# A change to a kernel

A Trainium2 kernel in raw Bass. Each change is traced through the code before it is run; then its result is given, and at the end why.

## The inputs

From the reference program:

~~~python
D_MODEL = 1024
BATCH = 1
SEQ = 256
DEPTH = 2
DEC_BATCH = 8
DEC_SEQ = 1
PAST_LEN = 2048
PAGE_SIZE = 128
RWKV_HEADS = 8
RWKV_HEAD_DIM = 64
RWKV_WIDTH = RWKV_HEADS * RWKV_HEAD_DIM
DECAY_LORA = 64
ICLR_LORA = 64
GATE_LORA = 128
GN_EPS = 64e-5
MLA_HEADS = 8
QK_NOPE_DIM = 64
QK_ROPE_DIM = 32
V_HEAD_DIM = 64
MLA_WIDTH = MLA_HEADS * V_HEAD_DIM
Q_LORA = 256
KV_LORA = 128
ROPE_THETA = 10000.0
MLA_SCALE = (QK_NOPE_DIM + QK_ROPE_DIM) ** -0.5
Q_BLOCK = 128
RWKV_PROJ = 3 * RWKV_WIDTH + DECAY_LORA + ICLR_LORA + GATE_LORA
MLA_PROJ = Q_LORA + KV_LORA + QK_ROPE_DIM
IN_PROJ = RWKV_PROJ + MLA_PROJ
MIX_WIDTH = RWKV_WIDTH + MLA_WIDTH
N_MEM = 256
MEM_HEADS = 4
MEM_HEAD_DIM = D_MODEL // MEM_HEADS
D_FF = 2816
RMS_EPS = 1e-6
kernel_name = 'hymba_rwkv7_mla_macaron_step'
~~~

The reference program's inputs, by name, type and shape:

~~~text
x_prompt: float32 [1, 256, 1024]
x_sample: float32 [8, 1, 1024]
cache_ckv: float32 [2, 160, 128, 128]
cache_krope: float32 [2, 160, 128, 32]
state_wkv: float32 [2, 8, 8, 64, 64]
state_shift: float32 [2, 8, 1792]
cache_mem_k: float32 [2, 8, 256, 4, 256]
cache_mem_v: float32 [2, 8, 256, 4, 256]
page_table: int32 [8, 16]
mem_prompt: float32 [1, 256, 1024]
norm_ffn1: float32 [2, 1024]
ffn1_w_gate: float32 [2, 1024, 2816]
ffn1_w_up: float32 [2, 1024, 2816]
ffn1_w_down: float32 [2, 2816, 1024]
norm_mix: float32 [2, 1024]
w_in: float32 [2, 1024, 2208]
shift_mu: float32 [2, 1792]
rwkv_w0: float32 [2, 512]
rwkv_w_up: float32 [2, 64, 512]
rwkv_a0: float32 [2, 512]
rwkv_a_up: float32 [2, 64, 512]
rwkv_g_up: float32 [2, 128, 512]
rwkv_k_k: float32 [2, 512]
rwkv_k_a: float32 [2, 512]
rwkv_r_k: float32 [2, 8, 64]
rwkv_gn_w: float32 [2, 512]
rwkv_gn_b: float32 [2, 512]
mla_q_norm: float32 [2, 256]
mla_w_uq: float32 [2, 256, 768]
mla_kv_norm: float32 [2, 128]
mla_w_uk: float32 [2, 128, 8, 64]
mla_w_uv: float32 [2, 128, 8, 64]
w_out: float32 [2, 1024, 1024]
norm_cross: float32 [2, 1024]
norm_mem: float32 [2, 1024]
mem_w_q: float32 [2, 1024, 1024]
mem_w_k: float32 [2, 1024, 1024]
mem_w_v: float32 [2, 1024, 1024]
mem_w_o: float32 [2, 1024, 1024]
norm_ffn2: float32 [2, 1024]
ffn2_w_gate: float32 [2, 1024, 2816]
ffn2_w_up: float32 [2, 1024, 2816]
ffn2_w_down: float32 [2, 2816, 1024]
norm_final: float32 [1024]
~~~

## The kernel

This version passes the check below. Parts that the changes do not touch are left out, as marked.

~~~python
from contextlib import ExitStack
import numpy as np
import concourse.bass as bass
from concourse import mybir
ALU = mybir.AluOpType
ACT = mybir.ActivationFunctionType
AX = mybir.AxisListType
F32 = mybir.dt.float32
I32 = mybir.dt.int32
P = 128
DEPTH, D, SEQ, NS = 2, 1024, 256, 8
NT = SEQ + NS
KD = D // P
FF = 2816
KF = FF // P
H, HD = 8, 64
NJ = H // 2
RW = 14
NOPE, ROPE, CL = 64, 32, 128
QT = 2
PAST, PAGE = 2048, 128
JS = PAST // P
# ... lines 23 to 26 left out
MH, MD, NM = 4, 256, 256
MLA_SCALE = (NOPE + ROPE) ** -0.5
MEM_SCALE = MD ** -0.5
RMS_EPS, GN_EPS = 1e-6, 64e-5
DECAY_C = float(np.exp(-0.5))
NEG = -1e30
VEC = {}
for _name, _tiles in (("ffn1", 8), ("mix", 8), ("cross", 8), ("ffn2", 8), ("mem", 8), ("mu", 14), ("w0", 4),
                      ("a0", 4), ("k_k", 4), ("k_a", 4), ("r_k", 4), ("gn_w", 4), ("gn_b", 4), ("q_norm", 2),
                      ("kv_norm", 1)):
    VEC[_name] = (sum(t for _, t in VEC.values()), _tiles)
NV = sum(t for _, t in VEC.values())
# ... lines 39 to 43 left out
NC_ = sum(t for _, t in CON.values())
# ... lines 45 to 49 left out
C_IN, C_OUT, C_Q, C_MEMK, C_MEMV, C_O = 0, 9, 13, 17, 21, 25
# ... lines 51 to 57 left out
class Signal:
    def __init__(self, name, sem, total, where, unit):
        self.name, self.sem, self.unit, self.where = name, sem, unit, where
        self.base, self.per = total
        self.count = {"before": 0, "layer": 0, "after": 0}
    def by(self, instruction, times=1):
        instruction.then_inc(self.sem, self.unit)
        self.count[self.where["phase"]] += times
    def grant(self, engine):
        engine.sem_inc(self.sem, self.unit)
        self.count["before"] += 1
    def at(self, k):
        phase = self.where["phase"]
        if phase == "before":
            return self.sem, self.unit * k
        if phase == "after":
            return self.sem, self.unit * (self.base + DEPTH * self.per + k)
        return self.sem, self.where["layer"] * (self.unit * self.per) + (k + self.base) * self.unit
# ... lines 76 to 78 left out
    def by(self, instruction):
        self.shared.by(instruction)
        self.place = self.shared.count["layer"]
    def at(self, k):
        return self.shared.at(self.place)
# ... lines 84 to 94 left out
        self.engine, self.done = engine, done
    def __call__(self, instruction, signal=None):
        signal = signal or self.done
# ... lines 98 to 102 left out
        self.tensor, self.at, self.end = tensor, start, end
    def take(self, *dims, parts=P):
        n = int(np.prod(dims))
        assert self.at + n <= self.end, (self.at, n, self.end)
        ap = self.tensor[0:parts, self.at:self.at + n]
        self.at += n
        if len(dims) > 1:
            names = "abcd"[:len(dims)]
            ap = ap.rearrange(f"p ({' '.join(names)}) -> p {' '.join(names)}",
                              **{x: d for x, d in zip(names[1:], dims[1:])})
        return ap
def build(nc, t, totals):
# ... lines 115 to 117 left out
    def signal(name):
        if name in MILESTONE_OF:
            if name not in milestones:
                milestones[name] = Milestone(signal(MILESTONE_OF[name]), totals.get(name, 1))
            return milestones[name]
        if name not in signals:
            unit = 16 if "loaded" in name or "spread" in name or name == "stored" else 1
            signals[name] = Signal(name, ctx.enter_context(nc.semaphore(name)), totals.get(name, (0, 0)), where, unit)
        return signals[name]
    def sbuf(name, shape, dtype=F32):
        return ctx.enter_context(nc.sbuf_tensor(name, shape, dtype))
    with ctx:
        ctx.enter_context(nc.allow_non_contiguous_dma("small strided pieces"))
        bank = [ctx.enter_context(nc.psum_tensor(f"bank{i}", [P, 512], F32)) for i in range(8)]
        con = sbuf("con", [P, NC_])
        vectors = sbuf("vectors", [P, DEPTH * NV + KD])
        vec = sbuf("vec", [P, NV])
        ones = sbuf("ones", [P, P])
        xT = sbuf("xT", [P, KD, NT])
# ... lines 137 to 142 stand in the diff
        shift0 = sbuf("shift0", [P, RW, NS])
        small = sbuf("small", [P, NSW])
        spare = sbuf("spare", [P, 1])
        page_table = sbuf("page_table", [1, NS * JS], I32)
        ARENA = 25140
        arena = sbuf("arena", [P, ARENA])
        vec_dram = nc.dram_tensor("sample_vectors", (6, NS, H * HD), F32, kind="Internal").ap()
        out_dram = nc.dram_tensor("sample_outputs", (NS, H * HD), F32, kind="Internal").ap()
        def c(name, *dims):
            at, n = CON[name]
            ap = con[:, at:at + n]
            return ap if not dims else ap.rearrange("p (a b) -> p a b", a=dims[0])
        def v(name, k=0):
            at, _ = VEC[name]
            return vec[:, at + k:at + k + 1]
        def sw(name, **dims):
            at, n = SW[name]
# ... lines 160 to 166 stand in the diff
        r = Region(arena, 0, ARENA)
        p = r.take(RW, NT)
        MIX = r.at
        ptmp = r.take(2, NT + 1)
        diff = r.take(NT)
        cq = r.take(QT, NT)
        kr_raw = r.take(NT)
        qr = r.take(2, NT)
        kr_group_at = r.at
        kr_group = r.take(4, SEQ)
# ... lines 177 to 180 left out
        ckv = r.take(NT)
        kr = r.take(NT)
# ... lines 183 to 185 left out
        ckv_tok = r.take(2, CL)
# ... lines 187 to 189 left out
        s_o = r.take(NS, CL)
        record = [r.take(JS, REC) for _ in range(2)]
# ... lines 192 to 197 stand in the diff
        r = Region(arena, kr_group_at, prob_at)
        s_new = r.take(H, NS, parts=NS)
# ... lines 200 to 208 left out
        AR = r.take(NJ, 2, SEQ)
# ... lines 210 to 231 left out
        iclr = r.take(NJ, NT)
        kk = r.take(NJ, NT)
        w1 = r.take(NJ, NT)
        svb = r.take(6, HD)
        r = Region(ring_a[:].rearrange("p u g k n -> p (u g k n)"), 0, 4 * KD * P)
        S = r.take(32, HD)
# ... lines 238 to 240 left out
        lora = r.take(NT)
# ... lines 242 to 259 left out
        def load_page(engine, loaded, layer, b, j, at, times=1):
# ... lines 261 to 264 left out
        memg = r.take(KD, NM)
        KT = r.take(KD, NM)
        V = r.take(2, D)
# ... lines 268 to 270 left out
        m_prob_t = r.take(MH, 2, SEQ)
        mem_k = r.take(2, KD * NM)
        mem_v = r.take(2, 2 * D)
# ... lines 274 to 279 stand in the diff
        def tp(out, in_, n=P):
            return nc.tensor.transpose(out, in_, ident[0:n, 0:n])
        kept = {}
        def wait_apart(engine, *waits):
            for s, value in waits:
                engine.wait_ge(s, value)
            if engine.engine in kept:
                engine.reg_alu(kept[engine.engine], kept[engine.engine], 16 * 3, ALU.bitwise_and)
# ... lines 288 to 290 left out
        def use_register(engine):
            engine.wait_ge(signal("inputs_loaded").sem, engine.snap(kept[engine.engine]))
        block = ctx.enter_context(nc.Block())
        @block.sync
# ... lines 295 to 305 stand in the diff
                    for u in range(2):
# ... lines 307 to 312 stand in the diff
                        signal(f"down_loaded{u}").by(
                            sp.dma_start(ring_b[:, u], down[layer, 2 * i + u]), KD // 2)
                    if f == 0:
                        for b in range(2):
                            for n in range(4):
                                j = 4 * i + n
                                load_page(sp, signal(f"past_loaded{b}"), layer, b, j,
                                          record[b][:, bass.ds(j, 1), :].rearrange("p a f -> p (a f)"), KD // 2)
# ... lines 321 to 325 left out
            def blocks(layer):
                for n in range(C_BLOCKS):
                    if n == C_OUT:
                        for b in range(2, NS):
                            sp.wait_ge(*(signal("pv_ready").at(b - 2) if b > 2 else signal("proj_ready").at(18)))
                            sp.sem_inc(signal("record_free").sem, 1)
# ... lines 332 to 336 left out
                        sp.wait_ge(*signal("pv_ready").at(6))
                        sp.sem_inc(signal("record_free").sem, 1)
                    sp.wait_ge(*(used(n - C_SLOTS) if n >= C_SLOTS else signal("cross_ready").at(0)))
# ... lines 340 to 348 left out
        def _(pool):
            chain = Chain(pool, signal("pool_step"))
            stored = signal("stored")
# ... lines 352 to 354 left out
            with pool.Fori(0, DEPTH) as layer:
                where["layer"] = layer
                wait_apart(pool, signal("mix_added").at(0),
# ... lines 358 to 360 left out
                wait_apart(pool, signal("ckv_ready").at(1),
# ... lines 362 to 366 left out
                wait_apart(pool, signal("shifted").at(RW))
# ... lines 368 to 372 left out
                for n in range(6):
                    src = vec_dram[n].rearrange("b (h k) -> (b h) k", h=H)
                    src = src.rearrange("p (o k) -> p o k", o=1).broadcast_to([NS * H, 2, HD])
# ... lines 376 to 378 left out
                wait_apart(pool, stored.at(3))
# ... lines 380 to 382 left out
                    return ap.rearrange("p (o n) -> p o n", o=1).broadcast_to([P, H, CHUNK])
# ... lines 384 to 389 stand in the diff
                    chain(nc.gpsimd.tensor_tensor(XT[T], compact(T), mask(c("lvl", LEVELS)[:, 0, :]), ALU.mult))
                    chain(nc.gpsimd.tensor_tensor(XT[T], XT[T], mask(c("eye")), ALU.add), signal("xt_begun"))
# ... lines 392 to 402 left out
                wait_apart(pool, stored.at(4))
                wait_apart(pool, signal("z_out").at(4))
                stored.by(pool.dma_start(t["o_wkv"][layer], Z[4].rearrange("p (j v) -> p j v", j=NJ)))
                wait_apart(pool, stored.at(5))
# ... lines 407 to 418 left out
                wait_apart(pool, signal("mix_added").at(KD))
# ... lines 420 to 422 left out
                wait_apart(pool, signal("kt_out").at(KD))
# ... lines 424 to 430 left out
                wait_apart(pool, stored.at(7))
            use_register(pool)
            where["phase"] = "after"
            wait_apart(pool, signal("final_ready").at(1))
            stored.by(pool.dma_start(t["y"], hT[:]))
            wait_apart(pool, stored.at(1))
        @block.tensor
        def _(pe):
# ... lines 439 to 459 stand in the diff
                        at = f * (KD // 2) + i
                        pe.wait_ge(*signal(f"down_loaded{u}").at(at + 1))
                        pe.wait_ge(*signal(f"ffn_added{u}").at(at))
                        for k in range(KF):
                            last = mm(bank[4 + u][:, 0:NT], ring_b[:, u, k, :], hidden[:, k, :], k == 0, k == KF - 1)
                        signal(f"down_used{u}").by(last, KD // 2)
# ... lines 466 to 468 left out
            def project(first, tile, n, rhs, ready, width=NT, h=None):
                blk = first + tile // 2
                if tile % 2 == 0:
# ... lines 472 to 479 stand in the diff
            def gate(n):
                if n == 0:
                    pe.wait_ge(*signal("small_loaded").at(2))
                    pe.wait_ge(*signal("kr_ready").at(1))
                    pe.wait_ge(*signal("lora_ready").at(2))
                if n >= 2:
                    pe.wait_ge(*signal("wa_out").at(n - 1))
                i, j = n % 2, n // 2
                signal("wa_ready").by(mm(bank[6 + n % 2][:, 0:NT], sw("wa_up")[64 * i:64 * i + 64, j * P:j * P + P],
                                         lora[64 * i:64 * i + 64, :]))
            def key_norm(j):
                if j == 0:
                    pe.wait_ge(*signal("kk_squared").at(1))
                if j < 2:
                    pe.wait_ge(*signal("wa_out").at(7 + j))
                else:
# ... lines 496 to 511 stand in the diff
                        gate(2 * n - 17)
# ... lines 513 to 516 left out
                pe.wait_ge(*signal("proj_out").at(18))
# ... lines 518 to 523 left out
                pe.wait_ge(*signal("ckv_ready").at(1))
# ... lines 525 to 694 left out
            def add(out, lhsT, rhs, start=False, stop=False):
# ... lines 696 to 702 left out
            def solve():
# ... lines 704 to 715 left out
                def turn(T, kind, b):
                    src = (AR[:, :, 0, :], Bt, Kt, p[:, 8:12, :])[kind]
# ... lines 718 to 839 left out
            def mix_out():
# ... lines 841 to 851 left out
                for n in range(KD):
                    if n >= 4:
                        pe.wait_ge(*signal("mix_added").at(n - 3))
# ... lines 855 to 873 stand in the diff
                    b, T = n, n % 2
# ... lines 875 to 951 left out
                for n in range(KD):
                    if n >= 4:
# ... lines 954 to 960 stand in the diff
                signal(name).grant(pe)
# ... lines 962 to 980 stand in the diff
            for u in range(2):
                pe.wait_ge(*signal(f"part_added{u}").at(0))
            sum_squares()
        @block.scalar
        def _(act):
            chain = Chain(act, signal("act_step"))
            def run(out, in_, func=ACT.Copy, done=None, **more):
                chain(nc.scalar.activation(out, in_, func, **more), signal(done) if done else None)
            def root(ap):
                k = signal("root_ready").count[where["phase"]] + 1
                act.wait_ge(*signal("inverse_ready").at(k))
                run(ap, ap, ACT.Sqrt, "root_ready")
            def root_of_norm(width=NT):
                run(spare[:, 0:1], spare[:, 0:1], ACT.Sqrt)
                root(rstd[:, 0:width])
            def ffn(f):
# ... lines 997 to 1038 stand in the diff
                for h in range(H):
                    act.wait_ge(*signal("qlat_ready").at(h + 1))
                    run(qlat[:, h, :], bank[h % 4][:, 0:NT], done="qlat_out")
                def exponentials(u):
# ... lines 1043 to 1045 left out
                    for i in range(nh):
                        row = prob[:, u % 2, i * n:i * n + n]
                        run(row, row, ACT.Exp, "exp_ready" if i == nh - 1 else None, scale=MLA_SCALE,
                            bias=stat[:, 2 * (u % 2), i:i + 1], accum_out=stat[:, 2 * (u % 2) + 1, i:i + 1])
# ... lines 1050 to 1058 left out
                def shares(b):
# ... lines 1060 to 1062 left out
                    run(s_prob[:, b % 2, :], bank[0][:, 0:512], ACT.Exp, "s_exp_ready", scale=MLA_SCALE,
                        bias=s_bias[:, b:b + 1], accum_out=s_sum[:, b:b + 1])
# ... lines 1065 to 1090 left out
            def rwkv():
                act.wait_ge(*signal("sample_out").at(1))
                act.wait_ge(*signal("stored").at(3))
# ... lines 1094 to 1132 left out
                run(e2.rearrange("p a b -> p (a b)"), oT_flat, ACT.Square, "gn_squared")
# ... lines 1134 to 1136 left out
                run(spare[:], spare[:], ACT.Sqrt)
                root(e2.rearrange("p a b -> p (a b)"))
# ... lines 1139 to 1149 stand in the diff
                def rows(n):
                    return m_rows[:, 2 * n:2 * n + 2, :].rearrange("p b m -> p (b m)")
# ... lines 1152 to 1181 left out
                for n in range(4):
                    act.wait_ge(*signal("mo_turned").at(n + 1))
                    for b in range(2):
                        run(o[:, :, SEQ + 2 * n + b].rearrange("p (h t) -> p t h", t=2),
                            bank[2 + n][:, 256 * b:256 * b + 256].rearrange("p (t h x) -> p t h x", t=2, h=MH)[:, :, :, 0],
# ... lines 1187 to 1196 stand in the diff
                root_of_norm()
                ffn(0)
# ... lines 1199 to 1201 left out
                cross()
# ... lines 1203 to 1207 left out
        def _(dve):
            chain = Chain(dve, signal("dve_step"))
            def out_of(done):
                return signal(done) if done else None
            def tt(out, a, b, op, done=None):
                chain(nc.vector.tensor_tensor(out, a, b, op), out_of(done))
            def ts(out, a, s1, op0, s2=None, op1=None, done=None):
                if op1 is None:
                    chain(nc.vector.tensor_scalar(out, a, s1, None, op0), out_of(done))
                else:
                    chain(nc.vector.tensor_scalar(out, a, s1, s2, op0, op1), out_of(done))
            def stt(out, a, s, b, op0, op1, done=None):
                chain(nc.vector.scalar_tensor_tensor(out=out, in0=a, scalar=s, in1=b, op0=op0, op1=op1), out_of(done))
            def copy(out, a, done=None):
                chain(nc.vector.tensor_copy(out, a), out_of(done))
# ... lines 1223 to 1233 left out
                return ap.rearrange("p a b -> p (a b)")
            def root_of_inverse(ap):
# ... lines 1236 to 1312 stand in the diff
                    if n in (9, 11):
                        for i in range(n - 9, n - 7):
                            dve.wait_ge(*signal("kk_norm").at(i + 1))
                            ts(w2[:, i, :], bank[6 + i % 2][:, 0:NT], 1e-24, ALU.max, done="kk_norm_out")
                    if 9 <= n < 13:
# ... lines 1318 to 1323 stand in the diff
                    chain(nc.vector.tensor_tensor_scan(cum[:, j, :], c("keep"), logw[:, j, 0:SEQ], 0.0,
                                                       ALU.mult, ALU.add))
                dve.wait_ge(*signal("ckv_turned").at(1))
                copy(ckv_tok.rearrange("p a b -> p (a b)"), bank[6][:, 0:256])
# ... lines 1328 to 1332 left out
                dve.wait_ge(*signal("iclr_ready").at(1))
# ... lines 1334 to 1362 left out
                def key_vectors():
                    dve.wait_ge(*signal("root_ready").at(signal("inverse_ready").count["layer"]))
# ... lines 1365 to 1451 left out
            def rwkv():
                dve.wait_ge(*signal("omla_out").at(NJ))
                dve.wait_ge(*signal("stored").at(3))
# ... lines 1455 to 1528 left out
                for j in range(NJ):
                    ts(e2[:, j, :], bank[j][:, 0:NT], 1.0 / HD, ALU.mult, GN_EPS, ALU.add)
                root_of_inverse(flat(e2))
                dve.wait_ge(*signal("gate_out").at(1))
                for j in range(NJ):
                    stt(oT[:, j, :], oT[:, j, :], v("gn_w", j), e2[:, j, :], ALU.mult, ALU.mult)
# ... lines 1535 to 1553 stand in the diff
                def row_maxima(u):
# ... lines 1555 to 1557 left out
                    ts(m_st[:, 2 + u, 0:2], m_st[:, 2 + u, 0:2], -MEM_SCALE, ALU.mult, done="m_max_ready")
# ... lines 1559 to 1569 left out
                tt(m_rows, m_rows, last_dim(m_st[:, 0, :], P, NS, NM), ALU.subtract, "ms_less_max")
                dve.wait_ge(*signal("ms_exp_ready").at(1))
                total(m_st[:, 1, :], m_rows)
                chain(nc.vector.reciprocal(m_st[:, 1, :], m_st[:, 1, :]))
                tt(m_rows, m_rows, last_dim(m_st[:, 1, :], P, NS, NM), ALU.mult, "ms_prob_ready")
                clear(squares)
# ... lines 1576 to 1581 stand in the diff
                clear(bank[n][:])
# ... lines 1583 to 1610 stand in the diff
    con = np.zeros((P, NC_), np.float32)
    def put(name, a):
        at, n = CON[name]
        con[:, at:at + n] = a.reshape(P, n)
# ... lines 1615 to 1640 left out
def kernel(**inputs):
# ... lines 1642 to 1698 left out
    ckv, kr = got["o_ckv"].transpose(0, 2, 1), got["o_krope"].transpose(0, 2, 1)
# ... lines 1700 to 1708 left out
~~~

## The check

Each version is built for the chip and then run in the instruction-level simulator with its race detector on. The run must end, and the outputs must be finite and agree with the reference within bounds. A version can fail by a data race, a semaphore race, a deadlock, NaN or inf, wrong values, a read of memory that it has not written, or a refusal by the build. The simulator fills memory that was never written with NaN and refuses most reads of bytes that still belong to an earlier tile.

## Change 1, to the kernel above

~~~diff
--- before.py
+++ after.py
@@ -137,6 +137,7 @@
         hT = sbuf("hT", [P, KD, NT])
         sq = sbuf("sq", [P, KD, NT])
         rstd = sbuf("rstd", [P, NT])
+        next_gain = sbuf("next_gain", [P, KD])
         ring_a = sbuf("ring_a", [P, 2, 2, KD, P])
         ring_b = sbuf("ring_b", [P, 2, KF, P])
         ring_c = sbuf("ring_c", [P, C_SLOTS, 2 * D])
@@ -160,7 +161,7 @@
             ap = small[:, at:at + n]
             return ap.rearrange(f"p ({' '.join(dims)}) -> p {' '.join(dims)}", **dims) if dims else ap
         ident = c("ident")
-        squares, mem_squares = sq[:, 2, :], sq[:, 3, :]
+        squares, mem_squares, mem_r = sq[:, 2, :], sq[:, 3, :], sq[:, 4, 0:NM]
         r = Region(arena, 0, ARENA)
         hidden = r.take(KF, NT)
         silu = r.take(2, NT)
@@ -192,6 +193,7 @@
         r = Region(arena, prob_at, prob_at + 5 * 512)
         qn = r.take(NJ, NT)
         qr_raw = r.take(2, NT)
+        mla_r = r.take(2, NT)
         r = Region(arena, MIX, MIX + 2 * (NT + 1) + NT + QT * NT + NT)
         s_prob = r.take(2, 512)
         s_pt = r.take(2, JS, H)
@@ -274,6 +276,7 @@
         m_rows = r.take(NS, NM)
         m_pt = r.take(NS, 2, MH)
         m_st = r.take(8, 8)
+        hx = o
         oT = mixT[:, 0:NJ, :]
         def mm(out, lhsT, rhs, start=True, stop=True):
             return nc.tensor.matmul(out, lhsT, rhs, start=start, stop=stop)
@@ -295,11 +298,9 @@
         def _(sp):
             where["phase"] = "before"
             loaded = signal("inputs_loaded")
-            loaded.by(sp.dma_start(con[:], t["constants"]))
             loaded.by(sp.dma_start(vectors[:], t["vectors"]))
             loaded.by(sp.dma_start(xT[:], t["x"]))
-            signal("table_loaded").by(sp.dma_start(page_table[:], t["page_table"]))
-            sp.wait_ge(*signal("table_loaded").at(1))
+            loaded.by(sp.dma_start(page_table[:], t["page_table"]))
             def ffn(f, layer):
                 gu, down = t[f"ffn{f + 1}_gu"], t[f"ffn{f + 1}_down"]
                 with sp.Fori(0, KF // 2) as i:
@@ -307,6 +308,7 @@
                         sp.wait_ge(*signal(f"gu_used{u}").at(f * (KF // 2) + i))
                         signal(f"gu_loaded{u}").by(
                             sp.dma_start(ring_a[:, u], gu[layer, 2 * i + u]), KF // 2)
+                sp.wait_ge(loaded.sem, 16 * 3)
                 with sp.Fori(0, KD // 2) as i:
                     for u in range(2):
                         sp.wait_ge(*signal(f"down_used{u}").at(f * (KD // 2) + i))
@@ -384,6 +386,7 @@
                 def keep_level(T, n):
                     signal("level_ready").by(
                         nc.gpsimd.tensor_tensor(Ml[T], compact(T), mask(c("lvl", LEVELS)[:, n, :]), ALU.mult))
+                wait_apart(pool, (signal("constants_loaded").sem, 16))
                 for T in range(2):
                     wait_apart(pool, signal("mb_out").at(T + 1))
                     keep_level(T, 1)
@@ -439,21 +442,34 @@
             def sum_squares(into=6, memory=False):
                 signal("sumsq_ready").by(mm(bank[into][:, 0:NT], ones[:], mem_squares if memory else squares))
             def ffn(f):
-                wait_apart(pe, signal("h_ready").at(6 * f + 1))
-                with pe.Fori(0, KF // 2) as i:
+                def gate_of(u, at, times, first=False):
+                    pe.wait_ge(*signal(f"gu_loaded{u}").at(at + 1))
+                    pe.wait_ge(*signal(f"gate_scaled{u}").at(at))
+                    for k in range(KD):
+                        if first:
+                            pe.wait_ge(*signal("h_ready").at((24 if f else 0) + k + 1 - KD))
+                        last = mm(bank[u][:, 0:NT], ring_a[:, u, 0, k, :], hT[:, k, :], k == 0, k == KD - 1)
+                    signal(f"gate_ready{u}").by(last, times)
+                def up_of(u, at, times):
+                    pe.wait_ge(*signal(f"hidden_ready{u}").at(at))
+                    for k in range(KD):
+                        last = mm(bank[2 + u][:, 0:NT], ring_a[:, u, 1, k, :], hT[:, k, :], k == 0, k == KD - 1)
+                    signal(f"gu_used{u}").by(last, times)
+                at = f * (KF // 2)
+                gate_of(0, at, 1, True)
+                if f:
+                    pe.wait_ge(*signal("squares_added").at(3 * KD))
+                else:
                     for u in range(2):
-                        at = f * (KF // 2) + i
-                        pe.wait_ge(*signal(f"gu_loaded{u}").at(at + 1))
-                        pe.wait_ge(*signal(f"silu_ready{u}").at(at))
-                        for k in range(KD):
-                            if k == KD // 2:
-                                pe.wait_ge(*signal("h_ready").at(6 * f + 2))
-                            last = mm(bank[u][:, 0:NT], ring_a[:, u, 0, k, :], hT[:, k, :], k == 0, k == KD - 1)
-                        signal(f"gate_ready{u}").by(last, KF // 2)
-                        pe.wait_ge(*signal(f"hidden_ready{u}").at(at))
-                        for k in range(KD):
-                            last = mm(bank[2 + u][:, 0:NT], ring_a[:, u, 1, k, :], hT[:, k, :], k == 0, k == KD - 1)
-                        signal(f"gu_used{u}").by(last, KF // 2)
+                        pe.wait_ge(*signal(f"part_added{u}").at(0))
+                sum_squares()
+                up_of(0, at, 1)
+                gate_of(1, at, 1)
+                up_of(1, at, 1)
+                with pe.Fori(1, KF // 2) as i:
+                    for u in range(2):
+                        gate_of(u, at + i, KF // 2 - 1)
+                        up_of(u, at + i, KF // 2 - 1)
                 wait_apart(pe, *(signal(f"hidden_ready{u}").at((f + 1) * (KF // 2)) for u in range(2)))
                 with pe.Fori(0, KD // 2) as i:
                     for u in range(2):
@@ -472,8 +488,8 @@
                     block_of(blk)
                 w = ring_c[:, blk % C_SLOTS, :].rearrange("p (u k n) -> p u k n", u=2, k=KD)
                 for k in range(KD):
-                    if h and tile == 0 and k % (KD // 2) == 0:
-                        pe.wait_ge(*signal("h_ready").at(h + 2 * k // KD))
+                    if h is not None and tile == 0:
+                        pe.wait_ge(*signal("h_ready").at(h + k + 1))
                     last = mm(bank[n][:, 0:width], w[:, tile % 2, k, :], rhs[:, k, 0:width], k == 0, k == KD - 1)
                 signal(ready).by(last)
                 return last
@@ -496,16 +512,22 @@
                     pe.wait_ge(*signal("kk_norm_out").at(j - 1))
                 signal("kk_norm").by(mm(bank[6 + j % 2][:, 0:NT], c("blk"), w2[:, j, :]))
             def mixing():
+                pe.wait_ge(signal("constants_loaded").sem, 16)
                 for n in range(18):
                     if n >= 4:
                         pe.wait_ge(*signal("proj_out").at(n - 3))
-                    project(C_IN, n, n % 4, hT, "proj_ready", h=3)
+                    project(C_IN, n, n % 4, hT, "proj_ready", h=0)
+                    if n == 0:
+                        for u in range(2):
+                            pe.wait_ge(*signal(f"part_added{u}").at(KD // 2))
+                        sum_squares()
                     if n == 5:
                         pe.wait_ge(*signal("mla_sq_ready").at(2))
                         for k in range(QT):
                             last = mm(bank[4][:, 0:NT], ones[:], sq[:, k, :], k == 0, k == QT - 1)
                         signal("mla_sum_ready").by(last)
                         signal("mla_sum_ready").by(mm(bank[5][:, 0:NT], ones[:], sq[:, QT, :]))
+                        pe.wait_ge(*signal("proj_out").at(4))
                         signal("rot_ready").by(mm(bank[6][:, 0:NT], c("rot"), kr_raw))
                     if 9 <= n < 13:
                         gate(2 * n - 18)
@@ -855,19 +877,20 @@
                         half(n, 0)
                     signal("mix_ready").by(half(n, 1))
             def cross():
-                pe.wait_ge(*signal("squares_added").at(KD))
-                pe.wait_ge(*signal("mix_added").at(KD))
-                sum_squares(5)
                 for n in range(KD):
                     if n >= 4:
                         pe.wait_ge(*signal("mq_out").at(n - 3))
-                    if n == 6:
+                    if n == 5:
                         pe.wait_ge(*signal("squares_added").at(2 * KD))
                         sum_squares(memory=True)
-                    project(C_Q, n, n % 4, hT, "mq_ready", h=5)
+                    project(C_Q, n, n % 4, hx, "mq_ready", h=KD)
+                    if n == 0:
+                        pe.wait_ge(*signal("squares_added").at(KD))
+                        pe.wait_ge(*signal("mix_added").at(KD))
+                        sum_squares(5)
                 pe.wait_ge(*signal("memg_ready").at(1))
                 for n in range(KD):
-                    pe.wait_ge(*signal("mq_out" if n < 4 else "kt_out").at(KD if n < 4 else n - 3))
+                    pe.wait_ge(*signal("mq_out" if n < 4 else "kt_out").at(n + 5 if n < 4 else n - 3))
                     project(C_MEMK, n, n % 4, memg, "kt_ready", NM)
                 pe.wait_ge(*signal("kt_out").at(KD))
                 for n in range(8):
@@ -954,7 +977,6 @@
                         pe.wait_ge(*signal("cross_added").at(n - 3))
                     project(C_O, n, n % 4, o, "cross_ready")
             where["phase"] = "before"
-            pe.wait_ge(*signal("inputs_loaded").at(3))
             pe.wait_ge(*signal("ones_ready").at(1))
             keep_register(pe)
             for name in 'gu_used0 gu_used1 down_used0 down_used1 cross_ready'.split():
@@ -962,19 +984,11 @@
             where["phase"] = "layer"
             with pe.Fori(0, DEPTH) as layer:
                 where["layer"] = layer
-                for u in range(2):
-                    pe.wait_ge(*signal(f"part_added{u}").at(0))
-                sum_squares()
                 ffn(0)
-                for u in range(2):
-                    pe.wait_ge(*signal(f"part_added{u}").at(KD // 2))
-                sum_squares()
                 mixing()
                 rwkv()
                 mix_out()
                 cross()
-                pe.wait_ge(*signal("squares_added").at(3 * KD))
-                sum_squares()
                 ffn(1)
             use_register(pe)
             where["phase"] = "after"
@@ -997,42 +1011,31 @@
                 with act.Fori(0, KF // 2) as i:
                     for u in range(2):
                         at = f * (KF // 2) + i
-                        act.wait_ge(*signal(f"gate_ready{u}").at(at + 1))
-                        act.wait_ge(*signal(f"hidden_ready{u}").at(at))
+                        act.wait_ge(*signal(f"gate_scaled{u}").at(at + 1))
                         signal(f"silu_ready{u}").by(
-                            nc.scalar.activation(silu[:, u, :], bank[u][:, 0:NT], ACT.Silu), KF // 2)
+                            nc.scalar.activation(silu[:, u, :], silu[:, u, :], ACT.Silu), KF // 2)
             def mixing():
-                dest = [cq[:, 0, :], cq[:, 1, :], ckv, kr_raw]
-                for n in range(18):
-                    act.wait_ge(*signal("proj_ready").at(n + 1))
-                    if n >= 6:
-                        act.wait_ge(*signal("shifted").at(n - 5))
-                    run(dest[n] if n < 4 else ptmp[:, n % 2, 1:NT + 1], bank[n % 4][:, 0:NT], done="proj_out")
-                    if n == 3:
-                        run(sq[:, 0:QT, :].rearrange("p a b -> p (a b)"), cq.rearrange("p a b -> p (a b)"),
-                            ACT.Square, "mla_sq_ready")
-                        run(sq[:, QT, :], ckv, ACT.Square, "mla_sq_ready")
-                    if n == 5:
-                        root(rstd[:])
-                        root(rstd[:])
-                    if n == 6:
-                        run(lora[0:64, :], p[0:64, 12, :], ACT.Tanh, "lora_ready")
-                        run(lora[64:P, :], p[64:P, 12, :], ACT.Copy, "lora_ready")
-                    if 9 <= n < 13:
-                        for i in range(2 * n - 18, 2 * n - 16):
-                            act.wait_ge(*signal("wa_ready").at(i + 1))
-                            run((iclr if i % 2 else w1)[:, i // 2, :], bank[6 + i % 2][:, 0:NT], done="wa_out")
-                    if n == 12:
+                act.wait_ge(*signal("proj_out").at(3))
+                run(sq[:, 0:QT, :].rearrange("p a b -> p (a b)"), cq.rearrange("p a b -> p (a b)"),
+                    ACT.Square, "mla_sq_ready")
+                run(sq[:, QT, :], ckv, ACT.Square, "mla_sq_ready")
+                root(mla_r[:, 0, :])
+                root(mla_r[:, 1, :])
+                act.wait_ge(*signal("shifted").at(1))
+                run(lora[0:64, :], p[0:64, 12, :], ACT.Tanh, "lora_ready")
+                run(lora[64:P, :], p[64:P, 12, :], ACT.Copy, "lora_ready")
+                for i in range(2 * NJ):
+                    act.wait_ge(*signal("wa_ready").at(i + 1))
+                    run((iclr if i % 2 else w1)[:, i // 2, :], bank[6 + i % 2][:, 0:NT], done="wa_out")
+                    if i == 5:
                         act.wait_ge(*signal("kk_raw").at(1))
                         run(w2.rearrange("p a b -> p (a b)"), kk.rearrange("p a b -> p (a b)"), ACT.Square, "kk_squared")
-                    if n == 14:
-                        for j in range(NJ):
-                            run(w1[:, j, :], w1[:, j, :], ACT.Sigmoid, bias=v("w0", j),
-                                done="decay_ready" if j == NJ - 1 else None)
-                    if n == 15:
-                        for j in range(NJ):
-                            run(iclr[:, j, :], iclr[:, j, :], ACT.Sigmoid, bias=v("a0", j),
-                                done="iclr_ready" if j == NJ - 1 else None)
+                for j in range(NJ):
+                    run(w1[:, j, :], w1[:, j, :], ACT.Sigmoid, bias=v("w0", j),
+                        done="decay_ready" if j == NJ - 1 else None)
+                for j in range(NJ):
+                    run(iclr[:, j, :], iclr[:, j, :], ACT.Sigmoid, bias=v("a0", j),
+                        done="iclr_ready" if j == NJ - 1 else None)
                 for j in range(NJ + 2):
                     act.wait_ge(*signal("q_ready").at(j + 1))
                     run(qn[:, j, :] if j < NJ else qr_raw[:, j - NJ, :], bank[j][:, 0:NT], done="q_out")
@@ -1139,11 +1142,7 @@
             oT_flat = oT.rearrange("p a b -> p (a b)")
             def cross():
                 root_of_norm()
-                for n in range(KD):
-                    if n == 6:
-                        root(rstd[:, 0:NM])
-                    act.wait_ge(*signal("mq_ready").at(n + 1))
-                    run(q[:, n, :], bank[n % 4][:, 0:NT], done="mq_out")
+                root(mem_r)
                 for n in range(KD):
                     act.wait_ge(*signal("kt_ready").at(n + 1))
                     run(KT[:, n, :], bank[n % 4][:, 0:NM], done="kt_out")
@@ -1187,10 +1186,9 @@
                             done="mo_out" if b else None)
             where["phase"] = "before"
             act.wait_ge(*signal("inputs_loaded").at(3))
+            signal("constants_loaded").by(act.dma_start(con[:], t["constants"]))
             act.wait_ge(*signal("ones_ready").at(1))
             run(spare[:], ones[:, 0:1])
-            for name in 'silu_ready0 silu_ready1'.split():
-                signal(name).grant(act)
             where["phase"] = "layer"
             with act.Fori(0, DEPTH) as layer:
                 where["layer"] = layer
@@ -1236,77 +1234,79 @@
                 k = signal("inverse_ready").count[where["phase"]] + 1
                 chain(nc.vector.reciprocal(ap, ap), signal("inverse_ready"))
                 dve.wait_ge(*signal("root_ready").at(k))
-            def inverse_rms(out, sums, n, eps):
-                ts(out, sums, 1.0 / n, ALU.mult, eps, ALU.add)
+            def stats(n, out, width=NT, into=6):
+                dve.wait_ge(*signal("sumsq_ready").at(n))
+                ts(out, bank[into][:, 0:width], 1.0 / D, ALU.mult, RMS_EPS, ALU.add)
                 root_of_inverse(out)
-            def norm(n, gain, src, dst, done, width=NT, into=6, halves=True):
-                dve.wait_ge(*signal("sumsq_ready").at(n))
-                ts(rstd[:, 0:width], bank[into][:, 0:width], 1.0 / D, ALU.mult, RMS_EPS, ALU.add)
-                root_of_inverse(rstd[:, 0:width])
-                for k in range(KD):
-                    stt(dst[:, k, 0:width], src[:, k, 0:width], gain(k), rstd[:, 0:width], ALU.mult, ALU.mult,
-                        done if k == KD - 1 or k == KD // 2 - 1 and halves else None)
             def add_square(src, into, part):
                 n = src.shape[-1]
                 tt(sq[:, part, 0:n], src, src, ALU.mult)
                 tt(into[:, 0:n], into[:, 0:n], sq[:, part, 0:n], ALU.add, "squares_added")
-            def ffn(f):
-                wait_apart(dve, signal("h_ready").at(6 * f + 2))
+            def ffn(f, gain):
+                stats(4 * f + 1, rstd[:])
+                wait_apart(dve, signal("h_ready").at(24 if f else 0))
                 with dve.Fori(0, KF // 2) as i:
                     for u in range(2):
                         at = f * (KF // 2) + i
+                        dve.wait_ge(*signal(f"gate_ready{u}").at(at + 1))
+                        dve.wait_ge(*signal(f"hidden_ready{u}").at(at))
+                        signal(f"gate_scaled{u}").by(
+                            nc.vector.tensor_tensor(silu[:, u, :], bank[u][:, 0:NT], rstd[:], ALU.mult), KF // 2)
                         dve.wait_ge(*signal(f"silu_ready{u}").at(at + 1))
                         dve.wait_ge(*signal(f"gu_used{u}").at(at + 1))
                         signal(f"hidden_ready{u}").by(
                             nc.vector.tensor_tensor(hidden[:, 2 * i + u, :], silu[:, u, :], bank[2 + u][:, 0:NT],
                                                     ALU.mult), KF // 2)
                 clear(squares)
-                wait_apart(dve, signal("h_ready").at(6 * f + 2))
-                with dve.Fori(0, KD // 2) as i:
-                    for u in range(2):
-                        at = f * (KD // 2) + i
-                        dve.wait_ge(*signal(f"down_used{u}").at(at + 1))
-                        signal(f"ffn_added{u}").by(
-                            nc.vector.scalar_tensor_tensor(out=xT[:, 2 * i + u, :], in0=bank[4 + u][:, 0:NT],
-                                                           scalar=0.5, in1=xT[:, 2 * i + u, :], op0=ALU.mult,
-                                                           op1=ALU.add), KD // 2)
-                        dve.wait_ge(*signal(f"ffn_added{u}").at(at + 1))
-                        signal(f"part_ready{u}").by(
-                            nc.vector.tensor_tensor(sq[:, u, :], xT[:, 2 * i + u, :], xT[:, 2 * i + u, :],
-                                                    ALU.mult), KD // 2)
-                        dve.wait_ge(*signal(f"part_ready{u}").at(at + 1))
-                        signal(f"part_added{u}").by(
-                            nc.vector.tensor_tensor(squares, squares, sq[:, u, :], ALU.add), KD // 2)
-                        dve.wait_ge(*signal(f"part_added{u}").at(at + 1))
-                for u in range(2):
-                    dve.wait_ge(*signal(f"ffn_added{u}").at((f + 1) * (KD // 2)))
+                for n in range(KD):
+                    u, at = n % 2, f * (KD // 2) + n // 2
+                    dve.wait_ge(*signal(f"down_used{u}").at(at + 1))
+                    stt(sq[:, u, :], bank[4 + u][:, 0:NT], 0.5, rstd[:], ALU.mult, ALU.mult, f"ffn_added{u}")
+                    tt(xT[:, n, :], xT[:, n, :], sq[:, u, :], ALU.add)
+                    ts(hT[:, n, :], xT[:, n, :], gain(n), ALU.mult, done="h_ready")
+                    tt(sq[:, u, :], xT[:, n, :], xT[:, n, :], ALU.mult)
+                    tt(squares, squares, sq[:, u, :], ALU.add, f"part_added{u}")
             def mixing():
+                dve.wait_ge(signal("constants_loaded").sem, 16)
                 for u in range(2):
                     clear(ptmp[:, u, 0:1])
                 clear(kr_group.rearrange("p a b -> p (a b)"))
                 clear(qr_group.rearrange("p a b c -> p (a b c)"))
-                dve.wait_ge(*signal("mla_sum_ready").at(1))
-                inverse_rms(rstd[:], bank[4][:, 0:NT], QT * P, RMS_EPS)
+                stats(2, rstd[:])
+                def evict(n):
+                    dve.wait_ge(*signal("proj_ready").at(n + 1))
+                    tt((cq[:, 0, :], cq[:, 1, :], ckv, kr_raw)[n] if n < 4 else ptmp[:, n % 2, 1:NT + 1],
+                       bank[n % 4][:, 0:NT], rstd[:], ALU.mult, "proj_out")
+                for n in range(4):
+                    evict(n)
+                rooted = signal("root_ready").at(signal("inverse_ready").count["layer"] + 1)
+                rooted_too = signal("root_ready").at(signal("inverse_ready").count["layer"] + 2)
+                for i, n in enumerate((QT * P, CL)):
+                    dve.wait_ge(*signal("mla_sum_ready").at(i + 1))
+                    ts(mla_r[:, i, :], bank[4 + i][:, 0:NT], 1.0 / n, ALU.mult, RMS_EPS, ALU.add)
+                    chain(nc.vector.reciprocal(mla_r[:, i, :], mla_r[:, i, :]), signal("inverse_ready"))
+                evict(4)
+                evict(5)
+                dve.wait_ge(*rooted)
                 for k in range(QT):
-                    stt(cq[:, k, :], cq[:, k, :], v("q_norm", k), rstd[:], ALU.mult, ALU.mult,
+                    stt(cq[:, k, :], cq[:, k, :], v("q_norm", k), mla_r[:, 0, :], ALU.mult, ALU.mult,
                         "cq_ready" if k else None)
-                dve.wait_ge(*signal("mla_sum_ready").at(2))
-                inverse_rms(rstd[:], bank[5][:, 0:NT], CL, RMS_EPS)
-                stt(ckv, ckv, v("kv_norm"), rstd[:], ALU.mult, ALU.mult, "ckv_ready")
+                dve.wait_ge(*rooted_too)
+                stt(ckv, ckv, v("kv_norm"), mla_r[:, 1, :], ALU.mult, ALU.mult, "ckv_ready")
                 dve.wait_ge(*signal("rot_ready").at(1))
                 tt(kr, kr_raw, c("cos"), ALU.mult)
                 tt(diff, bank[6][:, 0:NT], c("sin"), ALU.mult)
                 tt(kr, kr, diff, ALU.add, "kr_ready")
-                for g in range(4):
-                    copy(kr_group[32 * g:32 * g + 32, g, :], kr[32 * g:32 * g + 32, 0:SEQ])
                 dve.wait_ge(*signal("small_loaded").at(2))
                 for n, j in enumerate(MIXED):
-                    dve.wait_ge(*signal("proj_out").at(5 + n))
                     src = ptmp[:, n % 2, :]
                     tt(diff[:, 0:SEQ], src[:, 0:SEQ], src[:, 1:SEQ + 1], ALU.subtract)
                     tt(diff[:, SEQ:NT], shift0[:, j, :], src[:, SEQ + 1:NT + 1], ALU.subtract)
                     stt(p[:, j, :], diff, v("mu", j), src[:, 1:NT + 1], ALU.mult, ALU.add)
                     copy(shift_out[:, j, :], src[:, SEQ:NT + 1], "shifted")
+                    if n == 0:
+                        for g in range(4):
+                            copy(kr_group[32 * g:32 * g + 32, g, :], kr[32 * g:32 * g + 32, 0:SEQ])
                     if NJ <= j < 2 * NJ:
                         i = j - NJ
                         ts(kk[:, i, :], kc[:, i, :], v("k_k", i), ALU.mult, done="kk_raw" if i == NJ - 1 else None)
@@ -1318,6 +1318,8 @@
                         i = n - 9
                         chain(nc.vector.reciprocal(w2[:, i, :], w2[:, i, :]),
                               signal("inverse_ready") if i == NJ - 1 else None)
+                    if n + 6 < 18:
+                        evict(n + 6)
                 dve.wait_ge(*signal("decay_ready").at(1))
                 ts(flat(logw), flat(w1), -DECAY_C, ALU.mult, done="logw_ready")
                 for j in range(NJ):
@@ -1535,19 +1537,33 @@
                     stt(oT[:, j, :], oT[:, j, :], v("gn_b", j), bonus[:, j, :], ALU.add, ALU.add)
                     tt(oT[:, j, :], oT[:, j, :], gate[:, j, :], ALU.mult, "rwkv_mixed")
                 clear(squares)
+                dve.wait_ge(*signal("stored").at(5))
                 for n in range(KD):
                     dve.wait_ge(*signal("mix_ready").at(n + 1))
                     tt(xT[:, n, :], xT[:, n, :], bank[4 + n % 4][:, 0:NT], ALU.add, "mix_added")
+                    ts(hx[:, n, :], xT[:, n, :], v("cross", n), ALU.mult, done="h_ready")
                     add_square(xT[:, n, :], squares, n % 2)
             def cross():
-                dve.wait_ge(*signal("stored").at(5))
-                norm(3, lambda k: v("cross", k), xT, hT, "h_ready", into=5)
+                stats(3, rstd[:], into=5)
                 clear(mem_squares)
                 dve.wait_ge(*signal("mem_loaded").at(1))
-                for k in range(KD):
-                    add_square(memg[:, k, :], mem_squares, k % 2)
-                dve.wait_ge(*signal("stored").at(5))
-                norm(4, lambda k: v("mem", k), memg, memg, "memg_ready", NM, halves=False)
+                for n in range(KD):
+                    if n < KD // 2:
+                        for k in (2 * n, 2 * n + 1):
+                            add_square(memg[:, k, :], mem_squares, k % 2)
+                    dve.wait_ge(*signal("mq_ready").at(n + 1))
+                    tt(q[:, n, :], bank[n % 4][:, 0:NT], rstd[:], ALU.mult, "mq_out")
+                    if n == 4:
+                        dve.wait_ge(*signal("sumsq_ready").at(4))
+                        ts(mem_r, bank[6][:, 0:NM], 1.0 / D, ALU.mult, RMS_EPS, ALU.add)
+                        rooted = signal("root_ready").at(signal("inverse_ready").count["layer"] + 1)
+                        chain(nc.vector.reciprocal(mem_r, mem_r), signal("inverse_ready"))
+                    if n in (5, 6):
+                        if n == 5:
+                            dve.wait_ge(*rooted)
+                        for k in range(4 * (n - 5), 4 * (n - 5) + 4):
+                            stt(memg[:, k, :], memg[:, k, :], v("mem", k), mem_r, ALU.mult, ALU.mult,
+                                "memg_ready" if k == KD - 1 else None)
                 for n in range(8):
                     dve.wait_ge(*signal("v_ready").at(n + 1))
                     copy(V[:, n % 2, (n // 2) * 256:(n // 2) * 256 + 256], bank[4 + n % 2][:, 0:256], "v_out")
@@ -1576,6 +1592,7 @@
                 for n in range(KD):
                     dve.wait_ge(*signal("cross_ready").at(n + 1))
                     tt(xT[:, n, :], xT[:, n, :], bank[n % 4][:, 0:NT], ALU.add, "cross_added")
+                    ts(hT[:, n, :], xT[:, n, :], v("ffn2", n), ALU.mult, done="h_ready")
                     add_square(xT[:, n, :], squares, n % 2)
             where["phase"] = "before"
             for n in range(6):
@@ -1583,28 +1600,29 @@
             chain(nc.vector.memset(ones[:], 1.0), signal("ones_ready"))
             dve.wait_ge(*signal("inputs_loaded").at(3))
             keep_register(dve)
+            for k in range(KD):
+                ts(hT[:, k, :], xT[:, k, :], vectors[:, k:k + 1], ALU.mult, done="h_ready")
             clear(squares)
             for k in range(KD):
                 add_square(xT[:, k, :], squares, k % 2)
-            for name in 'part_added0 part_added1 hidden_ready0 hidden_ready1 ffn_added0 ffn_added1 mix_added cross_added'.split():
+            for name in 'part_added0 part_added1 gate_scaled0 gate_scaled1 hidden_ready0 hidden_ready1 ffn_added0 ffn_added1 mix_added cross_added'.split():
                 signal(name).grant(dve)
             where["phase"] = "layer"
             with dve.Fori(0, DEPTH) as layer:
                 where["layer"] = layer
                 copy(vec[:], vectors[:, bass.ds(layer * NV, NV)])
-                norm(1, lambda k: v("ffn1", k), xT, hT, "h_ready")
-                ffn(0)
-                norm(2, lambda k: v("mix", k), xT, hT, "h_ready")
+                copy(next_gain[:], vectors[:, bass.ds(layer * NV + NV, KD)])
+                ffn(0, lambda k: v("mix", k))
                 mixing()
                 rwkv()
                 cross()
-                norm(5, lambda k: v("ffn2", k), xT, hT, "h_ready")
                 dve.wait_ge(*signal("stored").at(7))
-                ffn(1)
+                ffn(1, lambda k: next_gain[:, k:k + 1])
             use_register(dve)
             where["phase"] = "after"
-            norm(1, lambda k: vectors[:, DEPTH * NV + k:DEPTH * NV + k + 1], xT, hT, "final_ready",
-                 halves=False)
+            stats(1, rstd[:])
+            for k in range(KD):
+                tt(hT[:, k, :], hT[:, k, :], rstd[:], ALU.mult, "final_ready" if k == KD - 1 else None)
     return ({name: (s.count["before"], s.count["layer"]) for name, s in signals.items()}
             | {name: m.place for name, m in milestones.items()})
 def lay_out_constants():
~~~

### Trace

1. Hunks in order.
- `next_gain` [P, KD] is added, 32 bytes per partition. `mem_r` is `sq[:, 4, 0:NM]`, `mla_r` goes after `qr_raw` in the prob region, and `hx = o`.
- SP: `con` leaves `inputs_loaded`, `page_table` joins it, and a wait for 48 comes before the down loop.
- Pool, PE and DVE wait for `constants_loaded` 16. ACT issues that DMA.
- PE `ffn`: peeled first trip, `gate_of`/`up_of`, banks 0 to 3, `sum_squares` (bank 6) after the first gate. `gate_scaled{u}` is new.
- `project`: one `h_ready` wait per k. `mixing` and `cross` move `sum_squares` after their first projection. `mq_out` waits change.
- ACT: `silu` in place, evictions removed, roots on `mla_r` and `mem_r`.
- DVE: `stats`, `gate_scaled`, unrolled down loop writing `hT` (`h_ready`), `evict`, `hx`, `mq_out`, `ffn2` gain after `cross_added`.
- Main loops: waits and `sum_squares` removed from PE's layer body, `norm` calls removed from DVE.

2. Space and operands. The region at `prob_at` holds 4·264 + 2·264 + 2·264 = 2112 of 2560 floats, so `mla_r` fits. The new DVE tensor_tensor reads have one PSUM input and one SBUF input, which stays within the Trainium skill's limit of at most one PSUM tensor input for a VectorE instruction.

3. Inputs. `inputs_loaded` is raised by `vectors`, `xT` and `page_table`, three DMAs, so 48 still means all landed. PE drops its own wait, but its first read of `hT` waits for `h_ready`, which DVE raises after `inputs_loaded.at(3)`. `ones` has its own wait. `con` is waited for on PE at the head of `mixing`, on DVE likewise, and on Pool before `mask(c("lvl"...))`. The body of `keep_register` is left out. No printed read of `con` comes earlier.

4. `h_ready` counts. DVE gives 8 before the loop, and per layer 8 in `ffn(0)`, 8 in `rwkv` (`hx`), 8 in cross and 8 in `ffn(1)`: base 8, per 32. PE `ffn(0)`, k = 0, layer 0: `at(0 + 1 - 8)` is 1. Layer 1: 32 + 1 = 33, the first one from `ffn(1)`. Mixing asks 8 + k + 1, cross 16 + k + 1, and `ffn(1)` `at(24 + k + 1 - 8)`, the cross ones. All four match their producers.

5. FFN counts. `gate_ready{u}` gets 1 plus 10 loop trips, 11 per ffn; `gu_used{u}` the same. `gate_scaled{u}` has one grant, so trip 0 passes, trip 1 needs trip 0's scale, and trip 10 needs trip 9's. The grant of `silu_ready` is gone together with the PE wait `silu_ready{u}.at(at)`, and DVE asks `at(at + 1)`. ACT needs `gate_scaled`, which DVE issues after `stats`, which needs `sum_squares`, which PE issues right after `gate_of(0)`. There is no cycle.

6. `sumsq_ready` per layer: ffn(0) 1, mixing 2, cross 3, memory 4, ffn(1) 5. The `stats` calls ask 1, 2, 3 and 5, and the memory wait asks 4. These agree.

7. Mixing. Can DVE and PE block each other? DVE evicts 0 to 3, then waits for `mla_sum_ready`. PE reaches n = 5 with `proj_out(2)`, and ACT squares after `proj_out(3)`. `rot` waits for `proj_out(4)`, already given. At DVE trip 9 the evictions 0 to 14 are done (`evict(n + 6)` at trip 8), so `proj_out` is 15. PE at n = 17 needs 14, so its last projection is not held. The `ptmp` slot of `evict(n + 6)` is n % 2, just consumed by trip n. Some key-norm placement lines are left out, but nothing printed closes a cycle.

8. Cross. For KT n < 4 the bank n was last filled by projection n + 4, and the wait is `mq_out` n + 5, which covers its reader. The memory `sum_squares` at n = 5 needs `squares_added.at(2 * KD)`. DVE adds all eight by its trip 3, and PE needs only `mq_out(2)` there, so this closes too.

9. Bank reuse where `sum_squares` moved later. Before mixing's project 0 writes bank 0, the last reader of bank 0 is `gate_scaled0`; PE has waited for `hidden_ready` of the whole ffn, which follows the scale. For cross's project 0, `mix_out` uses banks 4 to 7, read as `bank[4 + n % 4]`. `sum_squares(5)` still waits for `mix_added.at(KD)`. Both close.

10. Same question for `ffn(1)` after cross. The last projections are `project(C_O, n, n % 4, o, "cross_ready")` with `pe.wait_ge(*signal("cross_added").at(n - 3))` for n ≥ 4. So n = 4 fills bank 0 again, n = 5 bank 1, and n = 7 waits only for `cross_added` 4, the reader of n = 3. DVE reads bank 0 the second time in `tt(xT[:, n, :], xT[:, n, :], bank[n % 4][:, 0:NT], ALU.add, "cross_added")` at n = 4, and raises `cross_added` 5.
Before the change PE ran `pe.wait_ge(*signal("squares_added").at(3 * KD))` ahead of `ffn(1)`, which followed all eight adds. Now `gate_of(0, at, 1, True)` comes first and that wait stands after it.

11. What holds the first gate matmul of `ffn(1)`? `gu_loaded0.at(12)` is a weight DMA, whose printed wait is `gu_used0`, from `ffn(0)`. `gate_scaled0.at(11)` was met in `ffn(0)`. `h_ready.at(17)` for k = 0 follows only `cross_added` 1. PE's program order adds `cross_added` 4. The matmul k = 0 then writes `bank[0][:, 0:NT]` with start set. Nothing printed orders it after DVE's read of bank 0 at n = 4. The wait that would, `h_ready.at(21)`, is met only at k = 4, after four matmuls have written the bank. Some SP lines between the layers' pieces are left out; the printed ones give no wait for `cross_added` 5.

12. Does timing hide it? After add 3, DVE still has the gain multiply, the square and the sum, each chained, before add 4. PE in that time does eight matmuls of n = 7 and starts the gate. The Trainium skill says TensorE writing and VectorE reading one PSUM bank and quadrant at once is a collision that hardware does not arbitrate. An overwrite before the read would also lose the projection.

13. Other places. The gate into bank 1 comes after `squares_added.at(3 * KD)`, so only bank 0 is exposed. `ffn(0)` of layer 1 writes bank 0 last read by `ffn(1)` scales, covered by `hidden_ready`. `hT` is rewritten in cross while PE reads `o`, and PE's last read of `hT` before that was in `mix_out`, which DVE's waits for `mix_ready` cover, so no conflict. `o` as `hx` is overwritten by attention output only after q is used.

14. Weighing: the counts, banks and operands checked elsewhere close. The unguarded write of bank 0 by the first gate of `ffn(1)` against DVE's fifth cross addition remains, and it occurs in layer 0 already. The forecast is a data race on PSUM bank 0; a hidden SP wait is the only thing that could order it.

Verdict before the run: it fails with a data race (chance of passing: 9 in 100).

### Result

The version failed with a data race.

~~~text
PsumBankConflict: PSUM bank conflict (core 0): PE WRITE(bank0) and the earlier DVE READ(bank0) both use PSUM bank 0, partitions 0-31, and nothing orders them: the earlier instruction is DVE instruction #542 and engine PE is only synchronized with DVE instructions through #538.
Prior Instruction I-7816 : DVE TensorTensor wait:S[cross_ready]>=R[DVE_tmp_6872] out=[dt.float32@xT_set+1056:[[2112, 128], [1, 264]]] in=[dt.float32@xT_set+1056:[[2112, 128], [1, 264]], dt.float32@bank0_set:[[512, 128], [1, 264]]] op=AluOpType.add  update:S[cross_added]++1
Current Instruction I-4748 :  PE Matmult wait:S[h_ready]>=R[PE_tmp_4745] out=[dt.float32@bank0_set:[[512, 128], [1, 264]]] in=[dt.float32@hT_set:[[2112, 128], [1, 264]], dt.float32@ring_a_set:[[4096, 128], [1, 128]]] start_tensor_calc=True stop_tensor_calc=False tile_size=(128, 128) tile_position=(0, 0) 
~~~

## Trying a fix

Step 11 found it. I-7816, DVE #542, is the n = 4 add (xT+1056 = 4 × 264); #538 is the n = 3 add. I-4748 is the k = 0 gate matmul. PE must wait for `cross_added` 5 before that first bank 0 write.

~~~diff
--- before.py
+++ after.py
@@ -457,4 +457,6 @@
                     signal(f"gu_used{u}").by(last, times)
                 at = f * (KF // 2)
+                if f:
+                    pe.wait_ge(*signal("cross_added").at(KD // 2 + 1))
                 gate_of(0, at, 1, True)
                 if f:
~~~

`cross_added` 5 is raised by the last cross-phase read of bank 0, so the gate follows it in both layers. It needs only `cross_ready` 5, which PE has already issued, so no cycle arises, and no count changes. Bank 1 and the up banks stay behind `squares_added.at(3 * KD)`. The remaining risk is a hidden fault in the rest of `ffn(1)`, layer 1 or the final phase, where left-out lines take part. Chance of passing: 84 in 100.

The patched version passed the check.

The run confirms that waiting for `cross_added` 5 closes the race and that no other fault shows in the check; the patched version was not run on a chip. It cures the fault. "PE must wait for `cross_added` 5" is too narrow: asking `h_ready.at(21)` before the first gate would also order the read. `cross_added` 4 already held the gate, by the last projection ahead of it, so the gate gives up only the chance to start before the fifth cross addition is done; it may still overlap the last three.

## Why change 1 failed

Two engines that use one PSUM bank in the same 32-partition quadrant need an order between them; the Trainium skill's PSUM page agrees that hardware does not arbitrate. Before the change, `squares_added.at(3 * KD)` stood ahead of `ffn(1)`, and `norm(5, ...)` wrote `hT` only after all the adds, so either one protected the bank. A chip can suffer a collision or lose the projection, depending on timing.

The trace in hindsight. The forecast was right. Steps 10 and 11 decided it. The result settles step 11's doubt about left-out SP lines: nothing orders the pair. Step 12's guess that the gate starts before add 4 is not borne out, since the message names the DVE read as the earlier access; the race does not need it. The pass of the patched version supports step 13's claim that only bank 0 is exposed. Step 3 rested on the omitted body of `keep_register`, step 7 on omitted key-norm lines; the patched version keeps both, so the check's pass covers them.

To carry over. When a matmul is moved ahead of a wait so that it can start on partial inputs, check the last reader of its output bank: per-piece input waits for k = 0 say nothing about a later piece that still sits in that bank.
